# Reordering the first index chunk's start-up: DMA issue order, hi/lo splits shared between ScalarE and VectorE, matmul product order and warm-up length

A Trainium2 kernel in raw Bass, reviewed for correctness before it was run.

## The reference

~~~python
import math
import jax, jax.numpy as jnp
from jax import lax
import numpy as np
D_MODEL = 2048
BATCH = 1
SEQ = 256
DEPTH = 1
HEAD_DIM = 128
A_HEADS = 8
A_WIDTH = A_HEADS * HEAD_DIM
IDX_HEADS = 16
IDX_DIM = 64
TOPK_MAX = 256
B_HEADS = 4
B_WIDTH = B_HEADS * 2 * HEAD_DIM
Q_BLOCK = 128
ROPE_THETA = 10000.0
NORM_EPS = 1e-6
SUBLN_EPS = 1e-5
SPLIT_SIZES = (
    A_WIDTH, A_WIDTH, A_WIDTH, A_WIDTH,
    IDX_HEADS * IDX_DIM, IDX_DIM, IDX_HEADS,
    B_WIDTH, B_WIDTH, B_WIDTH, B_WIDTH,
    D_MODEL, D_MODEL,
)
IN_COLS = sum(SPLIT_SIZES)
kernel_name = 'hybrid_dsa_diffattn_gated_merge'
def rms_norm(x, gain, eps=NORM_EPS):
    xf = x.astype(jnp.float32)
    y = xf * lax.rsqrt(jnp.mean(xf * xf, axis=-1, keepdims=True) + eps)
    return (y * gain.astype(jnp.float32)).astype(x.dtype)
def rope_tables(positions, dim):
    inv_freq = ROPE_THETA ** (-jnp.arange(0, dim, 2, dtype=jnp.float32) / dim)
    ang = positions.astype(jnp.float32)[..., None] * inv_freq
    return jnp.cos(ang), jnp.sin(ang)
def apply_rope(x, cos, sin):
    shape = cos.shape[:2] + (1,) * (x.ndim - 3) + cos.shape[-1:]
    c = cos.reshape(shape).astype(x.dtype)
    s = sin.reshape(shape).astype(x.dtype)
    x1, x2 = jnp.split(x, 2, axis=-1)
    return jnp.concatenate([x1 * c - x2 * s, x2 * c + x1 * s], axis=-1)
def setup_inputs(seed: int = 0) -> dict:
    key = jax.random.key(seed)
    ks = jax.random.split(key, 16)
    f32 = jnp.float32
    x = jax.random.normal(ks[0], (BATCH, SEQ, D_MODEL), f32)
    positions = jnp.broadcast_to(jnp.arange(SEQ, dtype=jnp.int32), (BATCH, SEQ))
    norm_gain = 1.0 + 0.02 * jax.random.normal(ks[1], (DEPTH, D_MODEL), f32)
    w_in = jax.random.normal(ks[2], (DEPTH, D_MODEL, IN_COLS), f32) * D_MODEL ** -0.5
    a_q_gain = 1.0 + 0.02 * jax.random.normal(ks[3], (DEPTH, HEAD_DIM), f32)
    a_k_gain = 1.0 + 0.02 * jax.random.normal(ks[4], (DEPTH, HEAD_DIM), f32)
    b_q_gain = 1.0 + 0.02 * jax.random.normal(ks[5], (DEPTH, HEAD_DIM), f32)
    b_k_gain = 1.0 + 0.02 * jax.random.normal(ks[6], (DEPTH, HEAD_DIM), f32)
    lambda_q1 = 0.1 * jax.random.normal(ks[7], (DEPTH, HEAD_DIM), f32)
    lambda_k1 = 0.1 * jax.random.normal(ks[8], (DEPTH, HEAD_DIM), f32)
    lambda_q2 = 0.1 * jax.random.normal(ks[9], (DEPTH, HEAD_DIM), f32)
    lambda_k2 = 0.1 * jax.random.normal(ks[10], (DEPTH, HEAD_DIM), f32)
    b_subln_gain = 1.0 + 0.02 * jax.random.normal(ks[11], (DEPTH, 2 * HEAD_DIM), f32)
    w_o_a = jax.random.normal(ks[12], (DEPTH, A_WIDTH, D_MODEL), f32) * A_WIDTH ** -0.5
    w_o_b = jax.random.normal(ks[13], (DEPTH, B_WIDTH, D_MODEL), f32) * B_WIDTH ** -0.5
    w_out = jax.random.normal(ks[14], (DEPTH, D_MODEL, D_MODEL), f32) * D_MODEL ** -0.5
    return {'x': x, 'positions': positions, 'norm_gain': norm_gain, 'w_in': w_in,
            'a_q_gain': a_q_gain, 'a_k_gain': a_k_gain, 'b_q_gain': b_q_gain, 'b_k_gain': b_k_gain,
            'lambda_q1': lambda_q1, 'lambda_k1': lambda_k1, 'lambda_q2': lambda_q2, 'lambda_k2': lambda_k2,
            'b_subln_gain': b_subln_gain, 'w_o_a': w_o_a, 'w_o_b': w_o_b, 'w_out': w_out}
def reference(x, positions, norm_gain, w_in, a_q_gain, a_k_gain, b_q_gain, b_k_gain,
              lambda_q1, lambda_k1, lambda_q2, lambda_k2, b_subln_gain, w_o_a, w_o_b, w_out):
    B, S, _ = x.shape
    nb = S // Q_BLOCK
    topk = min(TOPK_MAX, S // 4)
    offsets = np.cumsum(SPLIT_SIZES)[:-1].tolist()
    cos_h, sin_h = rope_tables(positions, HEAD_DIM)
    cos_i, sin_i = rope_tables(positions, IDX_DIM)
    key_idx = jnp.arange(S)
    q_idx_blocks = jnp.arange(S).reshape(nb, Q_BLOCK)
    def to_blocks(t):
        return jnp.swapaxes(t.reshape((B, nb, Q_BLOCK) + t.shape[2:]), 0, 1)
    def from_blocks(t):
        return jnp.swapaxes(t, 0, 1).reshape((B, S) + t.shape[3:])
    for l in range(DEPTH):
        h = rms_norm(x, norm_gain[l])
        proj = jnp.einsum('bsd,dn->bsn', h, w_in[l])
        (qa, ka, va, ga, qi, ki, wi, qb, kb, vb, gb, ma, mb) = jnp.split(proj, offsets, axis=-1)
        qa = apply_rope(rms_norm(qa.reshape(B, S, A_HEADS, HEAD_DIM), a_q_gain[l]), cos_h, sin_h)
        ka = apply_rope(rms_norm(ka.reshape(B, S, A_HEADS, HEAD_DIM), a_k_gain[l]), cos_h, sin_h)
        va = va.reshape(B, S, A_HEADS, HEAD_DIM)
        qi = apply_rope(qi.reshape(B, S, IDX_HEADS, IDX_DIM), cos_i, sin_i)
        ki = apply_rope(ki, cos_i, sin_i)
        wi = wi * (IDX_HEADS ** -0.5 * IDX_DIM ** -0.5)
        def a_block(args):
            qa_b, qi_b, wi_b, t_b = args
            rel = jax.nn.relu(jnp.einsum('bqhd,bsd->bqhs', qi_b, ki).astype(jnp.float32))
            score = jnp.einsum('bqhs,bqh->bqs', rel, wi_b.astype(jnp.float32))
            causal = key_idx[None, :] <= t_b[:, None]
            score = jnp.where(causal[None], score, -jnp.inf)
            _, sel = lax.top_k(score, topk)
            k_sel = jax.vmap(lambda kk, ii: kk[ii])(ka, sel)
            v_sel = jax.vmap(lambda vv, ii: vv[ii])(va, sel)
            s = jnp.einsum('bqhd,bqkhd->bqhk', qa_b, k_sel).astype(jnp.float32) * HEAD_DIM ** -0.5
            valid = (sel <= t_b[None, :, None])[:, :, None, :]
            p = jax.nn.softmax(jnp.where(valid, s, -jnp.inf), axis=-1)
            return jnp.einsum('bqhk,bqkhd->bqhd', p.astype(v_sel.dtype), v_sel)
        oa = lax.map(a_block, (to_blocks(qa), to_blocks(qi), to_blocks(wi), q_idx_blocks))
        oa = from_blocks(oa).reshape(B, S, A_WIDTH)
        lambda_init = 0.8 - 0.6 * math.exp(-0.3 * l)
        lam = (jnp.exp(jnp.sum(lambda_q1[l].astype(jnp.float32) * lambda_k1[l].astype(jnp.float32)))
               - jnp.exp(jnp.sum(lambda_q2[l].astype(jnp.float32) * lambda_k2[l].astype(jnp.float32)))
               + lambda_init)
        qb = apply_rope(rms_norm(qb.reshape(B, S, B_HEADS, 2, HEAD_DIM), b_q_gain[l]), cos_h, sin_h)
        kb = apply_rope(rms_norm(kb.reshape(B, S, B_HEADS, 2, HEAD_DIM), b_k_gain[l]), cos_h, sin_h)
        vb = vb.reshape(B, S, B_HEADS, 2 * HEAD_DIM)
        def b_block(args):
            q_b, t_b = args
            s = jnp.einsum('bqhcd,bshcd->bhcqs', q_b, kb).astype(jnp.float32) * HEAD_DIM ** -0.5
            causal = key_idx[None, :] <= t_b[:, None]
            p = jax.nn.softmax(jnp.where(causal[None, None, None], s, -jnp.inf), axis=-1)
            attn = p[:, :, 0] - lam * p[:, :, 1]
            return jnp.einsum('bhqs,bshe->bqhe', attn.astype(vb.dtype), vb)
        ob = from_blocks(lax.map(b_block, (to_blocks(qb), q_idx_blocks)))
        ob = (rms_norm(ob, b_subln_gain[l], SUBLN_EPS) * (1.0 - lambda_init)).reshape(B, S, B_WIDTH)
        ya = jnp.einsum('bsc,cd->bsd', oa * jax.nn.silu(ga), w_o_a[l])
        yb = jnp.einsum('bsc,cd->bsd', ob * jax.nn.silu(gb), w_o_b[l])
        merged = jax.nn.sigmoid(ma) * ya + jax.nn.sigmoid(mb) * yb
        x = x + jnp.einsum('bsd,de->bse', merged, w_out[l])
    return x
_drawn_inputs = setup_inputs
def setup_inputs(seed=0):
    import zlib
    import numpy as np
    out = dict(_drawn_inputs(seed))
    spreads = {}
    factors = {'norm_gain': 4.18,
     'a_q_gain': 8.0,
     'a_k_gain': 8.0,
     'b_q_gain': 8.0,
     'b_k_gain': 8.0,
     'lambda_k1': 57.728,
     'lambda_q2': 7.039,
     'lambda_k2': 4.773,
     'b_subln_gain': 27.199,
     'lambda_q1': 8.0}
    for name, (base, spread) in spreads.items():
        noise = np.random.default_rng([zlib.crc32(name.encode()), seed]).standard_normal(out[name].shape)
        drawn = base * np.exp(spread * noise) if base else spread * noise
        out[name] = __import__('jax').numpy.asarray(drawn.astype(out[name].dtype))
    for name, factor in factors.items():
        out[name] = (out[name] * factor).astype(out[name].dtype)
    return out
~~~

## The kernel before

This version passed the check below.

Parts that the change does not touch are left out, as marked.

~~~python
from contextlib import ExitStack
import concourse.bass as bass
from concourse import mybir
from concourse.alu_op_type import AluOpType as ALU
ACT = mybir.ActivationFunctionType
F32 = mybir.dt.float32
F32R = mybir.dt.float32r
I32 = mybir.dt.int32
P = 128
D = 2048
S = 256
LAST_PIECES = ((0, slice(0, 512)), (1, slice(0, 256)), (1, slice(256, 512)))
RT = S // P
KT = D // P
HD = 128
IDX_HEADS, IDX_DIM = 16, 64
TOPK = S // 4
A_HEADS, B_HEADS = 8, 4
NORM_EPS, SUBLN_EPS = 1e-6, 1e-5
LAMBDA_INIT = 0.2
SCALE = HD ** -0.5
IDX_SCALE = IDX_HEADS ** -0.5 * IDX_DIM ** -0.5
CW = 512
X_CUTS = (0, 1, 2, 4, 6, 8, 10, 12, 14, 16)
X_FRONT = KT + HD // 2
EARLY = 3
X_OWN_AFTER = ((1, 3), (1, 5), (1, 7), (2, 1))
CK = 8
RING = 4
WARM_UP = 7
KIWI = IDX_DIM + IDX_HEADS
IDX_W = (384, 384, 256 + KIWI)
IDX_BLOCKS = tuple(w // P for w in IDX_W)
A_W = A_HEADS * HD
COL = {}
_at = 0
for _name, _width in (("qa", A_W), ("ka", A_W), ("va", A_W), ("ga", A_W), ("qi", A_W), ("kiwi", KIWI),
                      ("qb", A_W), ("kb", A_W), ("vb", A_W), ("gb", A_W), ("ma", D), ("mb", D)):
    COL[_name] = _at
    _at += _width
IN_COLS = _at
C_QK, C_V, C_G, C_M = 3, 11, 15, 19
C_O = 27
U_O = C_O * CK
U_W = U_O + 8 * 4
U_END = U_W + 4 * CK
C_INDEX = C_V + 1
U_TOPK = (C_INDEX + 4) * CK
U_A = U_TOPK + CK
U_B = U_A + 4 * A_HEADS
U_OGT = U_B + 8 * B_HEADS
assert U_OGT + 16 == U_O
NEG = -1.0e30
MARK = -3.0e38
TWO_PI_1 = 6.28125
TWO_PI_2 = 0.0019350051879882812
TWO_PI_3 = 3.0199159819e-07
ROUND = 12582912.0
PI_BELOW = 3.1415925
HALF_PI = 1.5707963267948966
def chunk_width(c):
    return IDX_W[c] if c < C_QK else CW
def chunk_bank(c):
    return 2 * ((c + 1) % 2)
def build_layer(nc, x, x_columns, positions, w_in, a_q_gain, a_k_gain, b_q_gain, b_k_gain,
# ... lines 66 to 68 left out
    with ExitStack() as ctx:
        place = [-(-nc.sbuf_base // 64) * 64]
        def sb(name, shape, dt=F32, at=None):
            size = 4
            for n in shape[1:]:
# ... lines 74 to 79 left out
        def sem(name):
            return ctx.enter_context(nc.semaphore(name))
# ... lines 82 to 91 left out
        QI, QA, KA, QB, KB = 0, 8, 16, 24, 32
# ... lines 93 to 101 left out
        gainT, freq = xt[:, 0:KT], xt[:, KT:X_FRONT]
        def x_tile(k):
            return xt[:, X_FRONT + k * S:X_FRONT + (k + 1) * S]
        ident = sb("ident", [P, P])
# ... lines 106 to 113 left out
        QB_COLS = 3 * P
# ... lines 115 to 156 left out
        ps = ctx.enter_context(nc.psum_tensor("ps", [P, 8, CW], F32))
# ... lines 158 to 173 left out
        chunk_out, tail_out = sem("chunk_out"), sem("tail_out")
        split_T, split_hi, split_lo = sem("split_T"), sem("split_hi"), sem("split_lo")
        reduced, sin_ready = sem("reduced"), sem("sin_ready")
        index_tables_ready, tables_ready = sem("index_tables_ready"), sem("tables_ready")
# ... lines 178 to 189 left out
        last_pieces, rest_added = sem("last_pieces"), sem("rest_added")
        dve_wrote = sem("dve_wrote")
        block = ctx.enter_context(nc.Block())
        @block.sync
        def _(sp):
            def load_x(j):
                at = slice(X_FRONT + X_CUTS[j] * S, X_FRONT + X_CUTS[j + 1] * S)
                sp.dma_start(xt[:, at], x_columns[:, at]).then_inc(x_landed[j], 16)
            def load_x_own(part):
                r, at = part // 2, slice((part % 2) * (D // 2), (part % 2 + 1) * (D // 2))
                sp.dma_start(x_own[:, r, at], x_rows[:, r, at]).then_inc(x_own_landed[r], 16)
            def load_first(u, j):
                sp.dma_start(raw[:, u, j, 0:IDX_W[0]],
                             w_in[0][(2 * u + j) * P:(2 * u + j + 1) * P, COL["qi"]:COL["qi"] + IDX_W[0]]
                             ).then_inc((raw_first[u], raw_landed[u])[j], 16)
            def load(slot, u, weights, k0, col, width=CW):
                if not isinstance(u, int) or u >= RING:
                    sp.wait_ge(lo_ready, u - (RING - 1))
                src = weights[0][k0 * P:(k0 + 2) * P, bass.ds(col, width)].rearrange("(k p) n -> p k n", p=P)
                sp.dma_start(raw[:, slot, :, 0:width], src).then_inc(raw_landed[slot], 16)
            def load_chunk(c, col, width=CW):
                for i in range(CK):
                    load(i % RING, c * CK + i, w_in, 2 * i, col, width)
            load_first(0, 0)
            load_x(1)
            load_first(0, 1)
            for u in range(1, EARLY):
                load_x(u + 1)
                load_first(u, 0)
                load_first(u, 1)
            for i in range(EARLY, CK):
                load_x(i + 1)
                load(i % RING, i, w_in, 2 * i, COL["qi"], IDX_W[0])
                if i == EARLY:
                    sp.dma_start(pos_i[:, :], positions).then_inc(phases_landed, 16)
            rows = [(gains[:, j], row) for j, row in enumerate((a_q_gain, a_k_gain, b_q_gain, b_k_gain))]
            rows += [(lams[:, j], row) for j, row in enumerate((lambda_q1, lambda_k1, lambda_q2, lambda_k2))]
            rows += [(sub_gain[:, :], b_subln_gain)]
            for c, col in ((1, COL["qi"] + IDX_W[0]), (2, COL["qi"] + IDX_W[0] + IDX_W[1])):
                for i in range(CK):
                    load(i % RING, c * CK + i, w_in, 2 * i, col, IDX_W[c])
                    if (c, i) in X_OWN_AFTER:
                        load_x_own(X_OWN_AFTER.index((c, i)))
                    for to, row in rows[i:i + 1] if c == 2 and i < CK - 1 else rows[i:] if c == 2 else ():
                        sp.dma_start(to, row[0].partition_broadcast(P)).then_inc(consts_landed, 16)
            with sp.Fori(0, 2) as branch:
                with sp.Fori(0, 4) as n:
                    load_chunk(C_QK + branch * 4 + n, branch * COL["qb"] + n * CW)
            for c, name in ((C_V, "va"), (C_V + 2, "vb"), (C_G, "ga"), (C_G + 2, "gb")):
                with sp.Fori(0, 2) as n:
                    load_chunk(n + c, n * CW + COL[name])
            with sp.Fori(0, 8) as n:
                load_chunk(n + C_M, n * CW + COL["ma"])
            def load_projections(n):
                for b, weights in enumerate((w_o_a, w_o_b)):
                    for i in range(4):
                        load(i, n * 8 + (U_O + 4 * b + i), weights, 2 * i, n * CW)
            load_projections(0)
            sp.wait_ge(split_lo, 16)
            sp.dma_start(g[:, :, :], x_rows).then_inc(res_landed, 16)
            with sp.Fori(1, 4) as n:
                load_projections(n)
            with sp.Fori(0, 4) as n:
                for i in range(CK):
                    load(i % RING, n * CK + (U_W + i), w_out, 2 * i, n * CW)
            for n in range(3):
                sp.wait_ge(tail_out, 8 + n + 1)
# ... lines 257 to 266 left out
        def _(pool):
# ... lines 268 to 275 left out
            for start in (0, 2 * P):
                blk = bias_b[:, start:start + P]
                last = nc.gpsimd.affine_select(out=blk, in_=blk, compare_op=ALU.is_ge, fill=NEG, base=0,
                                               pattern=[[-1, P]], channel_multiplier=1)
            last.then_inc(causal_ready, 1)
            wrote = [3]
            def mark(ins):
# ... lines 283 to 287 left out
            def root(out, mean, total, n, width, eps):
                mark(ts(mean, total, 1.0 / n, eps, ALU.mult, ALU.add))
                settle()
                return tt(out, mean, half[:, 0:width], ALU.pow)
            pool.wait_ge(x_landed[0], 16)
            pool.wait_ge(phases_landed, 16)
            mark(nc.gpsimd.tensor_copy(pos_f[:, :], pos_i[:, :]))
# ... lines 295 to 311 left out
            settle()
            tt(absr, turns, red1, ALU.subtract).then_inc(reduced, 1)
            pool.wait_ge(sin_ready, 2)
            mark(ts(nsin_t, sin_t, -1.0, None, ALU.mult))
# ... lines 316 to 326 left out
            for r, (c_r, *s_r) in enumerate(rows):
                for b in range(2):
                    half_b, other = slice(b * 64, b * 64 + 64), slice(64 - b * 64, 128 - b * 64)
                    tt(tab_c[:, :, r, half_b], gains[:, :, half_b],
                       c_r.unsqueeze(1).to_broadcast(half_shape), ALU.mult).then_inc(tables_ready, 1)
                    tt(tab_s[:, :, r, half_b], gains[:, :, other],
                       s_r[b].unsqueeze(1).to_broadcast(half_shape), ALU.mult).then_inc(tables_ready, 1)
            ts(sub_gain[:, :], sub_gain[:, :], 1.0 - LAMBDA_INIT, None, ALU.mult).then_inc(tables_ready, 1)
            for n in range(8):
                pool.wait_ge(h_squares, n + 1)
                root(r_h, ms_h, ss_h, HD, 8, NORM_EPS).then_inc(r_h_ready, 1)
            for h in range(B_HEADS):
                pool.wait_ge(o_squares, h + 1)
                root(r_o, ms_o, ss_o, 2 * HD, RT, SUBLN_EPS).then_inc(r_o_ready, 1)
        @block.tensor
        def _(pe):
            mm = nc.tensor.matmul
            def unit(u, slot, k0, s_hi, s_lo, bank, first, last, width=CW, stop_rows=()):
                w_hi, w_lo = (t[:, slot, :, 0:width] for t in (hi, lo))
                pe.wait_ge(lo_ready, u + 1)
                order = [(j, r) for j in range(2) for r in range(RT)]
                for j, r in order:
                    a_hi = s_hi[:, k0 + j, r * P:(r + 1) * P]
                    a_lo = s_lo[:, k0 + j, r * P:(r + 1) * P]
                    o = ps[:, bank + r, 0:width]
                    mm(o, a_hi, w_hi[:, j], start=first and j == 0, stop=False)
                    mm(o, a_hi, w_lo[:, j], start=False, stop=False)
                    ins = mm(o, a_lo, w_hi[:, j], start=False, stop=j == 1 and (last or r in stop_rows))
                ins.then_inc(unit_done, 1)
            def early_unit(u):
                def products(stationary, moving, j, first=False, last=False):
                    for r in range(RT):
                        ins = mm(ps[:, chunk_bank(0) + r, 0:IDX_W[0]], stationary[:, 2 * u + j, r * P:(r + 1) * P],
                                 moving[:, u % RING, j, 0:IDX_W[0]], start=first, stop=last)
                    return ins
                for j in range(2):
                    pe.wait_ge(hi_first if j == 0 and u < EARLY else hi_ready, u + 1)
                    pe.wait_ge(x_hi_first if j == 0 and u == 0 else split_hi, u + 1)
                    products(hT_hi, hi, j, first=u == 0 and j == 0)
                    pe.wait_ge(x_lo_first if j == 0 and u == 0 else split_lo, u + 1)
                    products(hT_lo, hi, j)
                for j in range(2):
                    pe.wait_ge(lo_first if j == 0 and u == 0 else lo_ready, u + 1)
                    ins = products(hT_hi, lo, j, last=u == CK - 1 and j == 1)
                ins.then_inc(unit_done, 1)
            def w_in_unit(c, i, bank, width=CW):
                if isinstance(c, int) and c == 0:
                    early_unit(i)
                    return
                if i == 0 and (not isinstance(c, int) or c >= 2):
                    pe.wait_ge(chunk_out, c - 1)
                unit(c * CK + i, i % RING, 2 * i, hT_hi, hT_lo, bank, i == 0, i == CK - 1, width)
            def transpose_roped(n, blocks=4):
                pe.wait_ge(rope_done, n + 1)
                if not isinstance(n, int) or n > 0:
                    pe.wait_ge(qkT_ready, n)
                for b in range(blocks):
                    for r in range(RT):
                        o = ps[:, T0 + b // 2, (b % 2) * S + r * P:(b % 2) * S + (r + 1) * P]
                        ins = nc.tensor.transpose(o.bitcast(F32R), roped_r[:, r, b * P:(b + 1) * P], ident_r[:, :])
                if isinstance(n, int) and n == C_QK - 1:
                    for r in range(RT):
                        ins = nc.tensor.transpose(ps[:, T0 + 1, r * P:(r + 1) * P].bitcast(F32R), kr_r[:, r, :], ident_r[:, :])
                ins.then_inc(qk_transposed, 1)
            def transpose_step(rows, bank):
                for b in range(2):
                    for r in range(RT):
                        o = ps[:, bank, b * S + r * P:b * S + (r + 1) * P]
                        ins = nc.tensor.transpose(o.bitcast(F32R), rows(b, r), ident_r[:, :])
                ins.then_inc(split_T, 1)
            def warm_up(count):
                for _ in range(count):
                    mm(ps[:, S0 + 1, 0:P], swapped[:, 0, 0:P], swapped[:, 0, 0:P], start=True, stop=True)
            pe.wait_ge(zeros_ready, 1)
            warm_up(WARM_UP)
            for c in range(C_QK + 2):
                for i in range(CK):
# ... lines 404 to 406 left out
                    if c >= 2 and i == 6:
                        transpose_roped(c - 1, IDX_BLOCKS[c - 1] if c <= C_QK else 4)
                    w_in_unit(c, i, chunk_bank(c), chunk_width(c))
            with pe.Fori(0, 3) as pair:
# ... lines 411 to 446 left out
            for c in range(C_V, C_O):
                for i in range(CK):
# ... lines 449 to 480 left out
                    if u >= U_OGT and i % 2 == 0:
                        n = (u - U_OGT) // 2
                        pe.wait_ge(og_ready, A_HEADS + B_HEADS)
                        if n >= 2:
                            pe.wait_ge(split_lo, 8 + n - 1)
                        transpose_step(lambda b, r: g_r[:, r, (2 * n + b) * P:(2 * n + b + 1) * P], T0 + n % 2)
                    w_in_unit(c, i, chunk_bank(c))
            def merged_step(n, half):
                if half == 0:
                    pe.wait_ge(merged, n + 1)
                pe.wait_ge(split_lo, n * 2 + (16 + half - 1))
                transpose_step(lambda b, r: stage_r[:, r, (2 * half + b) * P:(2 * half + b + 1) * P], T0 + half)
            def projections(n):
                for branch in range(2):
                    for i in range(4):
# ... lines 496 to 498 left out
                        if i == 0 and first:
                            pe.wait_ge(chunk_out, C_O - 1 + branch)
                            pe.wait_ge(split_lo, 8 + 4 * (branch + 1))
                        if i == 0 and not first:
                            pe.wait_ge(tail_out, n * 2 + (branch - 1))
                        unit(n * 8 + (U_O + 4 * branch + i), i, 8 * branch + 2 * i, ogT_hi, ogT_lo, 2 * branch,
                             i == 0, i == 3)
            def last_unit():
                slot = RING - 1
                pe.wait_ge(lo_ready, U_END)
                for n, (r, cols) in enumerate(LAST_PIECES):
                    o = ps[:, 2 + r if n == 0 else S0 + n - 1, cols]
# ... lines 511 to 520 left out
            for n in range(4):
                for i in range(CK):
# ... lines 523 to 526 left out
                    if n == 0 and i in (0, 6, 7):
                        pe.wait_ge(split_lo, {0: 22, 6: 23, 7: 24}[i])
                    if n == 3 and i == CK - 1:
                        last_unit()
# ... lines 531 to 534 left out
        def _(act):
            activation = nc.scalar.activation
            at = slice(0, X_FRONT + X_CUTS[1] * S)
            act.dma_start(xt[:, at], x_columns[:, at]).then_inc(x_landed[0], 16)
            def split_hi_step(t, dst, k0, bank):
                act.wait_ge(split_T, t - 7)
                activation(dst[:, bass.ds(k0, 2), :], ps[:, bank, :].rearrange("p (k s) -> p k s", k=2),
                           ACT.Copy).then_inc(split_hi, 1)
            def x_hi(t):
                for j in range(len(X_CUTS) - 1):
                    if X_CUTS[j] == 2 * t:
                        act.wait_ge(x_landed[j], 16)
                for k in (2 * t, 2 * t + 1):
                    ins = activation(hT_hi[:, k, :], x_tile(k), ACT.Copy, scale=gainT[:, k:k + 1])
                ins.then_inc(split_hi, 1)
            def early_hi(u, j):
                act.wait_ge((raw_first[u], raw_landed[u])[j], 16)
                activation(hi[:, u, j, 0:IDX_W[0]], raw[:, u, j, 0:IDX_W[0]],
                           ACT.Copy).then_inc((hi_first, hi_ready)[j], 1)
            def make_hi(u, slot, turn, width=CW):
                act.wait_ge(raw_landed[slot], turn * 16 + 16)
                if not isinstance(u, int) or u >= RING:
                    act.wait_ge(unit_done, u - (RING - 1))
                activation(hi[:, slot, :, 0:width], raw[:, slot, :, 0:width], ACT.Copy).then_inc(hi_ready, 1)
            def make_hi_ahead(c, i):
                width = chunk_width(c + (i + RING) // CK) if isinstance(c, int) else CW
                make_hi(c * CK + (i + RING), i % RING, c * 2 + (i // RING + 1), width)
            def chunk_to(c, dst, func=ACT.Copy, bank=None, width=CW):
                bank = chunk_bank(c) if bank is None else bank
                act.wait_ge(unit_done, c * CK + CK)
                for r in range(RT):
                    own = isinstance(c, int) and c < C_QK
                    ins = activation(dst(r), ps[:, bank + r, 0:width], func, scale=1.0 if own else rstd[:, r:r + 1])
                if isinstance(c, int) and c == C_QK - 1:
                    for r in range(RT):
                        ins = activation(kst[:, r, :], ps[:, bank + r, width:width + KIWI], func,
                                         scale=rstd[:, r:r + 1])
                ins.then_inc(chunk_out, 1)
            def index_chunk(n):
                if n > 0:
                    act.wait_ge(rope_done, n)
                width = IDX_BLOCKS[n] * P
                chunk_to(n, lambda r: stage[:, r, 0:width], width=width)
            def qk_chunk(n, bank):
                act.wait_ge(rope_done, n)
                chunk_to(n, lambda r: stage[:, r, :], bank=bank)
                act.wait_ge(chunk_out, n + 1)
                for r in range(RT):
                    for h in range(4):
                        at = slice(h * HD, (h + 1) * HD)
                        j = 4 * r + h
                        ins = activation(swapped[:, r, at], stage[:, r, at], ACT.Square,
                                         accum_out=ss_h[:, j:j + 1])
                ins.then_inc(h_squares, 1)
            def qkT_out(n):
                act.wait_ge(qk_transposed, n + 1)
                activation(qkT[:, bass.ds((n - C_QK) * 4 + QA, 4), :],
                           ps[:, T0:T0 + 2, :].rearrange("p a (b s) -> p (a b) s", b=2),
                           ACT.Copy).then_inc(qkT_ready, 1)
            def index_T_out(n):
                act.wait_ge(qk_transposed, n + 1)
                first, blocks = QI + sum(IDX_BLOCKS[:n]), IDX_BLOCKS[n]
                ins = activation(qkT[:, first:first + blocks, :],
                                 ps[:, T0:T0 + 2, :].rearrange("p a (b s) -> p (a b) s", b=2)[:, 0:blocks],
                                 ACT.Copy)
                if n == C_QK - 1:
                    ins = activation(kiT[:, :], ps[:, T0 + 1, 0:S], ACT.Copy)
                ins.then_inc(qkT_ready, 1)
            early_hi(0, 0)
            act.wait_ge(x_landed[0], 16)
            act.wait_ge(x_landed[1], 16)
            activation(hT_hi[:, 1, :], x_tile(1), ACT.Copy, scale=gainT[:, 1:2]).then_inc(split_hi, 1)
            early_hi(0, 1)
            for u in range(1, CK):
                x_hi(u)
                if u < EARLY:
                    early_hi(u, 0)
                    early_hi(u, 1)
                else:
                    make_hi(u, u % RING, u // RING, IDX_W[0])
            for i in range(4, CK):
                if i == CK - 1:
                    act.wait_ge(reduced, 1)
                    activation(sin_t, ang, ACT.Sin).then_inc(sin_ready, 1)
                    activation(cos_t, absr, ACT.Sin, scale=-1.0, bias=HALF_PI).then_inc(sin_ready, 1)
                make_hi_ahead(0, i)
            for c in range(1, C_QK + 2):
                for i in range(CK):
                    if c == 2 and i in (2, 4):
                        r = (i - 2) // 2
                        act.wait_ge(x_own_landed[r], 2 * 16)
                        junk = qkT[:, 8 * (r + 1):8 * (r + 2), :].rearrange("p a b -> p (a b)")
                        ins = activation(junk, x_own[:, r, :], ACT.Square, accum_out=ss_x[:, r:r + 1])
                        if r == RT - 1:
                            ins.then_inc(x_squares, 1)
                    if c == 1 and i == 0:
                        index_chunk(0)
                    if (c, i) == (3, 0):
                        act.wait_ge(rstd_ready, 1)
                    if c >= 2 and i == 0:
                        if c <= C_QK:
                            index_chunk(c - 1)
                        else:
                            qk_chunk(c - 1, chunk_bank(c - 1))
                    if (c, i) == (2, 1):
                        index_T_out(0)
                    if c >= 2 and i == 7:
                        (index_T_out if c <= C_QK else qkT_out)(c - 1)
                    make_hi_ahead(c, i)
            with act.Fori(0, 3) as pair:
                for turn in range(2):
                    c = pair * 2 + (C_QK + 2 + turn)
# ... lines 647 to 652 left out
            def exps(tile, buf, n):
                act.wait_ge(neg_max_ready, tile + 1)
                for t, at in enumerate((slice(0, P), slice(P, QB_COLS))):
                    j = 2 * n + t
# ... lines 657 to 659 left out
            def probsT_out(head, buf):
                act.wait_ge(probsT_psum, head + 1)
                activation(probsT[buf], ps[:, T0 + buf, 0:QB_COLS], ACT.Copy).then_inc(probsT_ready, 1)
            for c in range(C_V, C_O):
                for i in range(CK):
# ... lines 665 to 680 left out
                    if C_INDEX <= c < C_INDEX + 4 and i % 2 == 0:
                        h = 4 * (c - C_INDEX) + i // 2
                        act.wait_ge(idx_scores, h // 4 + 1)
                        if h >= 4:
                            act.wait_ge(idx_added, h - 3)
                        else:
                            act.wait_ge(rope_done, C_V)
                        activation(rel[h % 4], ps[:, T0 + h % 4, 0:QB_COLS], ACT.Relu).then_inc(idx_relu, 1)
                    if U_A <= u < U_B:
# ... lines 690 to 694 left out
                    if U_B <= u < U_OGT:
                        h, step = divmod(u - U_B, 8)
                        if u == U_B:
                            act.wait_ge(lam_sums, 1)
                            activation(lam_e, lam_s, ACT.Exp).then_inc(lam_exps, 1)
                        if step == 0:
# ... lines 701 to 704 left out
                        if step == 5:
                            act.wait_ge(heads_psum, A_HEADS + h + 1)
                            for t in range(RT):
                                ins = activation(masked[t][:, 0:2 * HD], ps[:, S0, t * 2 * HD:(t + 1) * 2 * HD],
                                                 ACT.Square, scale=inv_p[:, t:t + 1], accum_out=ss_o[:, t:t + 1])
                            ins.then_inc(o_squares, 1)
                    if u >= U_OGT and i % 2 == 0:
                        n = (u - U_OGT) // 2
                        split_hi_step(8 + n, ogT_hi, 2 * n, T0 + n % 2)
                        if n >= 1 and n <= 6:
                            act.wait_ge(chunk_out, C_M + n)
                            part = m[:, :, (n - 1) * CW:n * CW]
                            activation(part, part, ACT.Sigmoid).then_inc(gates_ready, 1)
# ... lines 718 to 736 left out
            at = slice(3 * CW + cols.start, 3 * CW + cols.stop)
            act.wait_ge(tail_out, 11 + 2)
            act.dma_start(out_rows[:, r, at], g[:, r, at]).then_inc(out_landed, 16)
        @block.vector
        def _(dve):
# ... lines 742 to 748 left out
            def split_lo_step(t, dst, src_hi, k0, bank):
                dve.wait_ge(split_hi, t + 1)
                tt(dst[:, bass.ds(k0, 2), :], ps[:, bank, :].rearrange("p (k s) -> p k s", k=2),
                   src_hi[:, bass.ds(k0, 2), :].bitcast(F32), ALU.subtract).then_inc(split_lo, 1)
            def x_lo_tile(k):
                return stt(hT_lo[:, k, :], x_tile(k), gainT[:, k:k + 1], hT_hi[:, k, :].bitcast(F32),
                           ALU.mult, ALU.subtract)
            def x_lo(t):
                dve.wait_ge(split_hi, t + 1)
                x_lo_tile(2 * t)
                x_lo_tile(2 * t + 1).then_inc(split_lo, 1)
            def make_lo(u, slot, width=CW):
                dve.wait_ge(hi_ready, u + 1)
                tt(lo[:, slot, :, 0:width], raw[:, slot, :, 0:width], hi[:, slot, :, 0:width].bitcast(F32),
                   ALU.subtract).then_inc(lo_ready, 1)
            def make_lo_ahead(c, i):
                width = chunk_width(c + (i + RING) // CK) if isinstance(c, int) else CW
                make_lo(c * CK + (i + RING), i % RING, width)
            def rope_products(n, width, cos_of, sin_of, rows, cols=CW):
# ... lines 768 to 772 left out
                for r in rows:
                    c_tab = cos_of(r).unsqueeze(1).to_broadcast([P, heads, width])
                    mark(tt(cos_out[:, r], src[:, r], c_tab, ALU.mult))
                    for b in range(2):
                        half_b, other = slice(b * hw, (b + 1) * hw), slice((1 - b) * hw, (2 - b) * hw)
                        s_tab = sin_of(r)[:, half_b].unsqueeze(1).to_broadcast([P, heads, hw])
                        mark(tt(sin_out[:, r, :, half_b], src[:, r, :, other], s_tab, ALU.mult))
            def rope_sum(cols=CW):
                settle()
                tt(roped[:, :, 0:cols], roped[:, :, 0:cols], swapped[:, :, 0:cols], ALU.add).then_inc(rope_done, 1)
            def norm_rope(n, i_tab, step):
                if step == 0:
# ... lines 785 to 787 left out
                    src = stage[:, :, :].rearrange("p r (h d) -> p (r h) d", d=HD)
                    mark(tt(src, src, r_h.unsqueeze(2).to_broadcast([P, 8, HD]), ALU.mult))
                elif step == 1:
                    settle()
                    rope_products(n, HD, lambda r: tab_c[:, bass.ds(i_tab, 1), r, :].squeeze(1),
                                  lambda r: tab_s[:, bass.ds(i_tab, 1), r, :].squeeze(1), range(RT))
                else:
                    rope_sum()
            def index_rope(n, step):
                if step == 0:
                    dve.wait_ge(index_tables_ready, 4 * RT)
                    dve.wait_ge(chunk_out, n + 1)
                    rope_products(n, IDX_DIM, lambda r: tab_ci[:, r, :], lambda r: tab_si[:, r, :], range(RT),
                                  IDX_BLOCKS[n] * P)
                if n == C_QK - 1 and step == 0:
                    mark(tt(k_cos, kst[:, :, 0:IDX_DIM], tab_ci, ALU.mult))
                    for b in range(2):
                        half_b, other = slice(b * 32, b * 32 + 32), slice(32 - b * 32, 64 - b * 32)
                        mark(tt(k_swap[:, :, half_b], kst[:, :, other], tab_si[:, :, half_b], ALU.mult))
                    dve.wait_ge(rstd_ready, 1)
                    for r in range(RT):
                        mark(ts(w_idx[:, r, :], kst[:, r, IDX_DIM:KIWI], rstd[:, r:r + 1], IDX_SCALE,
                                ALU.mult, ALU.mult))
                if n == C_QK - 1 and step == 1:
                    settle()
                    for b in range(2):
                        mark(tt(kr[:, :, b * IDX_DIM:(b + 1) * IDX_DIM], k_cos, k_swap, ALU.add))
                if step == 1:
                    rope_sum(IDX_BLOCKS[n] * P)
            nc.vector.memset(swapped[:, 0, 0:P], 0.0).then_inc(zeros_ready, 1)
            dve.wait_ge(x_landed[0], 16)
            ts(hT_hi[:, 0, :], x_tile(0), gainT[:, 0:1], None, ALU.mult).then_inc(x_hi_first, 1)
            dve.wait_ge(x_hi_first, 1)
            x_lo_tile(0).then_inc(x_lo_first, 1)
            dve.wait_ge(split_hi, 1)
            x_lo_tile(1).then_inc(split_lo, 1)
            for j in range(2):
                dve.wait_ge((hi_first, hi_ready)[j], 1)
                tt(lo[:, 0, j, 0:IDX_W[0]], raw[:, 0, j, 0:IDX_W[0]], hi[:, 0, j, 0:IDX_W[0]].bitcast(F32),
                   ALU.subtract).then_inc((lo_first, lo_ready)[j], 1)
            for u in range(1, CK):
                x_lo(u)
                make_lo(u, u % RING, IDX_W[0])
            for i in range(4, CK):
                make_lo_ahead(0, i)
            for c in range(1, C_QK + 2):
                for i in range(CK):
                    if c == 4 and i == 4:
                        dve.wait_ge(consts_landed, 9 * 16)
                        mark(tt(lam_prod[:, 0], lams[:, 0], lams[:, 1], ALU.mult))
                        mark(tt(lam_prod[:, 1], lams[:, 2], lams[:, 3], ALU.mult))
                        settle()
                        nc.vector.reduce_sum(lam_s, lam_prod, axis=mybir.AxisListType.X).then_inc(lam_sums, 1)
                    start = {1: 4, 2: 2}.get(c, 1)
                    if c <= C_QK and i in (start, start + 1):
                        index_rope(c - 1, i - start)
                    if c == C_QK + 1 and 1 <= i <= 3:
                        norm_rope(c - 1, 0, i - 1)
                    make_lo_ahead(c, i)
            before = wrote[0]
            for_each = 2 * (1 + 6)
            with dve.Fori(0, 3) as pair:
                wrote[0] = pair * for_each + before
                for turn in range(2):
                    c = pair * 2 + (C_QK + 2 + turn)
                    for i in range(CK):
                        if 1 <= i <= 3:
                            norm_rope(c - 1, pair + turn, i - 1)
                        make_lo_ahead(c, i)
            wrote[0] = before + 3 * for_each
            def masked_max(buf, bank, bias, n, tile):
                dve.wait_ge(scores, tile + 1)
                for t, at in enumerate((slice(0, P), slice(P, QB_COLS))):
                    j = 2 * n + t
                    mark(nc.vector.tensor_tensor_reduce(
                        out=masked[buf][:, at], in0=ps[:, bank, at], in1=bias[:, at], scale=1.0, scalar=MARK,
                        op0=ALU.add, op1=ALU.max, accum_out=max_s[:, j:j + 1]))
                settle()
                ts(neg_max[:, 2 * n:2 * n + 2], max_s[:, 2 * n:2 * n + 2], -SCALE, None,
                   ALU.mult).then_inc(neg_max_ready, 1)
            def topk_round():
                tiles = (slice(0, P), slice(P, QB_COLS))
# ... lines 870 to 956 left out
            def add_residual(u, n):
# ... lines 958 to 961 left out
                bank = 2 * (n % 2)
                tt(part, ps[:, bank:bank + 2, :], part, ALU.add).then_inc(tail_out, 1)
            def gate_a(n):
                dve.wait_ge(unit_done, n * 8 + (U_O + 4))
                part = m[:, :, bass.ds(n * CW, CW)]
                tt(part, ps[:, 0:2, :], part, ALU.mult).then_inc(tail_out, 1)
            def gate_b_and_merge(n):
                dve.wait_ge(unit_done, n * 8 + (U_O + 8))
                a_part, b_part = (m[:, :, bass.ds(n * CW + b * D, CW)] for b in range(2))
                tt(b_part, ps[:, 2:4, :], b_part, ALU.mult).then_inc(tail_out, 1)
                dve.wait_ge(tail_out, n * 2 + 2)
                dve.wait_ge(split_T, n * 2 + 8)
                tt(stage[:, :, :], a_part, b_part, ALU.add).then_inc(merged, 1)
            def merged_lo(n, half):
                t = n * 2 + half
# ... lines 977 to 1006 left out
            part = g[:, 1, 3 * CW:4 * CW]
            tt(part, ps[:, 3, :], part, ALU.add).then_inc(rest_added, 1)
            for n, (r, cols) in enumerate(LAST_PIECES):
                dve.wait_ge(last_pieces, n + 1)
                if n == 1:
                    dve.wait_ge(rest_added, 1)
                part = g[:, r, 3 * CW + cols.start:3 * CW + cols.stop]
                tt(part, ps[:, 2 + r if n == 0 else S0 + n - 1, cols], part, ALU.add).then_inc(tail_out, 1)
_INS = ["x", "x_columns", "positions", "w_in", "a_q_gain", "a_k_gain", "b_q_gain", "b_k_gain",
        "lambda_q1", "lambda_k1", "lambda_q2", "lambda_k2", "b_subln_gain", "w_o_a", "w_o_b", "w_out"]
def kernel(**inputs):
# ... lines 1018 to 1030 left out
    for name in _INS:
        a = _np.ascontiguousarray(laid_out[name] if name in laid_out else inputs[name])
        arrays[f"in_{name}"] = a
        args.append(nc.dram_tensor(f"in_{name}", a.shape, _mybir.dt.from_np(a.dtype), kind="ExternalInput").ap())
    args.append(nc.dram_tensor("out_0", (1, S, D), _mybir.dt.from_np(_np.dtype("float32")),
# ... lines 1036 to 1039 left out
~~~

## The change

The change shortens the start of the kernel, where the first weight units and the columns of x arrive together. Weights are now issued and split before the matching x tiles. TensorE runs both products that need only the high part of x before those that need its low part. For unit 1 the scaled high parts of x are shared: ScalarE makes tile 2 and VectorE makes tile 3, and the finer "first" semaphores are extended to this unit. One more warm-up matmul fills the wait.

~~~diff
--- before.py
+++ after.py
@@ -26,9 +26,9 @@
 EARLY = 3
 X_OWN_AFTER = ((1, 3), (1, 5), (1, 7), (2, 1))
 CK = 8
 RING = 4
-WARM_UP = 7
+WARM_UP = 8
 KIWI = IDX_DIM + IDX_HEADS
 IDX_W = (384, 384, 256 + KIWI)
 IDX_BLOCKS = tuple(w // P for w in IDX_W)
 A_W = A_HEADS * HD
@@ -213,14 +213,14 @@
             load_first(0, 0)
             load_x(1)
             load_first(0, 1)
             for u in range(1, EARLY):
-                load_x(u + 1)
                 load_first(u, 0)
                 load_first(u, 1)
+                load_x(u + 1)
             for i in range(EARLY, CK):
+                load(i % RING, i, w_in, 2 * i, COL["qi"], IDX_W[0])
                 load_x(i + 1)
-                load(i % RING, i, w_in, 2 * i, COL["qi"], IDX_W[0])
                 if i == EARLY:
                     sp.dma_start(pos_i[:, :], positions).then_inc(phases_landed, 16)
             rows = [(gains[:, j], row) for j, row in enumerate((a_q_gain, a_k_gain, b_q_gain, b_k_gain))]
             rows += [(lams[:, j], row) for j, row in enumerate((lambda_q1, lambda_k1, lambda_q2, lambda_k2))]
@@ -360,15 +360,16 @@
                                  moving[:, u % RING, j, 0:IDX_W[0]], start=first, stop=last)
                     return ins
                 for j in range(2):
                     pe.wait_ge(hi_first if j == 0 and u < EARLY else hi_ready, u + 1)
-                    pe.wait_ge(x_hi_first if j == 0 and u == 0 else split_hi, u + 1)
+                    pe.wait_ge(x_hi_first if j == 0 and u < 2 else split_hi, u + 1)
                     products(hT_hi, hi, j, first=u == 0 and j == 0)
-                    pe.wait_ge(x_lo_first if j == 0 and u == 0 else split_lo, u + 1)
-                    products(hT_lo, hi, j)
                 for j in range(2):
-                    pe.wait_ge(lo_first if j == 0 and u == 0 else lo_ready, u + 1)
-                    ins = products(hT_hi, lo, j, last=u == CK - 1 and j == 1)
+                    pe.wait_ge(lo_first if j == 0 and u < 2 else lo_ready, u + 1)
+                    products(hT_hi, lo, j)
+                for j in range(2):
+                    pe.wait_ge(x_lo_first if j == 0 and u < 2 else split_lo, u + 1)
+                    ins = products(hT_lo, hi, j, last=u == CK - 1 and j == 1)
                 ins.then_inc(unit_done, 1)
             def w_in_unit(c, i, bank, width=CW):
                 if isinstance(c, int) and c == 0:
                     early_unit(i)
@@ -605,14 +606,18 @@
             act.wait_ge(x_landed[1], 16)
             activation(hT_hi[:, 1, :], x_tile(1), ACT.Copy, scale=gainT[:, 1:2]).then_inc(split_hi, 1)
             early_hi(0, 1)
             for u in range(1, CK):
-                x_hi(u)
                 if u < EARLY:
                     early_hi(u, 0)
                     early_hi(u, 1)
                 else:
                     make_hi(u, u % RING, u // RING, IDX_W[0])
+                if u == 1:
+                    act.wait_ge(x_landed[2], 16)
+                    activation(hT_hi[:, 2, :], x_tile(2), ACT.Copy, scale=gainT[:, 2:3]).then_inc(x_hi_first, 1)
+                else:
+                    x_hi(u)
             for i in range(4, CK):
                 if i == CK - 1:
                     act.wait_ge(reduced, 1)
                     activation(sin_t, ang, ACT.Sin).then_inc(sin_ready, 1)
@@ -814,21 +819,31 @@
                         mark(tt(kr[:, :, b * IDX_DIM:(b + 1) * IDX_DIM], k_cos, k_swap, ALU.add))
                 if step == 1:
                     rope_sum(IDX_BLOCKS[n] * P)
             nc.vector.memset(swapped[:, 0, 0:P], 0.0).then_inc(zeros_ready, 1)
+            def early_lo(u, j):
+                dve.wait_ge((hi_first, hi_ready)[j], u + 1)
+                tt(lo[:, u, j, 0:IDX_W[0]], raw[:, u, j, 0:IDX_W[0]], hi[:, u, j, 0:IDX_W[0]].bitcast(F32),
+                   ALU.subtract).then_inc((lo_first, lo_ready)[j], 1)
             dve.wait_ge(x_landed[0], 16)
             ts(hT_hi[:, 0, :], x_tile(0), gainT[:, 0:1], None, ALU.mult).then_inc(x_hi_first, 1)
+            early_lo(0, 0)
+            early_lo(0, 1)
             dve.wait_ge(x_hi_first, 1)
             x_lo_tile(0).then_inc(x_lo_first, 1)
             dve.wait_ge(split_hi, 1)
             x_lo_tile(1).then_inc(split_lo, 1)
-            for j in range(2):
-                dve.wait_ge((hi_first, hi_ready)[j], 1)
-                tt(lo[:, 0, j, 0:IDX_W[0]], raw[:, 0, j, 0:IDX_W[0]], hi[:, 0, j, 0:IDX_W[0]].bitcast(F32),
-                   ALU.subtract).then_inc((lo_first, lo_ready)[j], 1)
-            for u in range(1, CK):
+            early_lo(1, 0)
+            early_lo(1, 1)
+            dve.wait_ge(x_landed[2], 16)
+            ts(hT_hi[:, 3, :], x_tile(3), gainT[:, 3:4], None, ALU.mult).then_inc(split_hi, 1)
+            dve.wait_ge(x_hi_first, 2)
+            x_lo_tile(2).then_inc(x_lo_first, 1)
+            dve.wait_ge(split_hi, 2)
+            x_lo_tile(3).then_inc(split_lo, 1)
+            for u in range(2, CK):
+                make_lo(u, u % RING, IDX_W[0])
                 x_lo(u)
-                make_lo(u, u % RING, IDX_W[0])
             for i in range(4, CK):
                 make_lo_ahead(0, i)
             for c in range(1, C_QK + 2):
                 for i in range(CK):
~~~

## The check

The check is the build for the chip, then a run in the instruction-level simulator with its race detector on. The run must end, and the outputs must be finite and agree with the reference within bounds. The ways it can end:

A. it passes
B. a data race: two accesses to the same memory (SBUF, PSUM or DRAM) that nothing orders, a PSUM bank conflict among them
C. a semaphore race: a wait that different increments can meet, or an increment or clear that is not ordered with a wait and can change what the wait sees
D. deadlock or hang: instructions wait on each other for ever, whether the build finds the cycle, the simulator stops, or the run times out
E. NaN or inf turns up in an output or on the way
F. wrong values: finite, but they differ from the reference by more than the check allows
G. a read of memory that was never written or still holds another tile's data, or an access out of bounds
H. the build refuses the kernel: no space, an operand or instruction that the hardware rules do not allow, or a check of the builder such as low-precision accumulation
I. the chip stops the program with an error

## The review, before the run

**Product order in `early_unit`.** `start` is still set only on the first `hT_hi` by `hi` product of unit 0, once per bank. `stop` moves to `products(hT_lo, hi, j, last=...)`, which now comes last. `unit_done` rides on the final matmul, so it covers the reads of `hi`, `lo`, `hT_hi` and `hT_lo`. This is safe.

**DMA order and deadlock.**
- `load(i % RING, i, ...)` now precedes `load_x(i + 1)`, so from i=4 each x load sits behind a `lo_ready >= i - 3` wait.
- i=4 needs `early_lo(0, 1)`.
- i=5 needs `early_lo(1, 1)`, which sits behind x tiles 0 and 1.
- i=6 needs `make_lo(2)`, behind tiles 2 and 3 from `load_x(2)`.
- i=7 needs `make_lo(3)`, behind `x_lo(2)` and so `load_x(3)`.
- All these loads are issued earlier. On ScalarE, `make_hi(4)` to `make_hi(7)` need `unit_done` 1 to 4, and those units need only x pieces already issued. No cycle was found.

**Weight semaphores.** `hi_first` and `hi_ready` are raised only by ScalarE; `lo_first` and `lo_ready` only by VectorE. PE's `u < 2` on `lo_first` matches the two `early_lo(u, 0)` calls, and unit 2 uses `lo_ready >= 3`. Reuse of `raw`, `hi` and `lo` slots is guarded as before.

**Totals.** `split_hi` and `split_lo` still end at 8 after the x phase, so the later waits (`t + 1`, 16, 22 to 24) keep their meaning. `x_hi_first` and `x_lo_first` end at 2.

**Numerics and layout.** Tile 3 is made by the same `ts` form as tile 0. Reordering the sums is harmless, and the eighth warm-up matmul repeats an existing one.

**Who increments `x_hi_first`.** Before, only VectorE did. Now VectorE raises it for tile 0 and ScalarE raises it for tile 2, with `activation(hT_hi[:, 2, :], ...).then_inc(x_hi_first, 1)`.
- Up to that point ScalarE waits only on DMA semaphores: `raw_first[0]`, `x_landed[0]`, `x_landed[1]`, `raw_landed[0]`, `raw_first[1]`, `raw_landed[1]`, `x_landed[2]`.
- SP issues all of those transfers without waiting on VectorE.
- So nothing orders ScalarE's increment after VectorE's. PE's `x_hi_first >= 1` for unit 0 and VectorE's own `dve.wait_ge(x_hi_first, 1)` can be met by tile 2 while tile 0 is unwritten.

**Who increments `split_hi`.** ScalarE raises it for tile 1, VectorE for tile 3, then ScalarE again in `x_hi(2)`.
- The first pair is ordered by `dve.wait_ge(split_hi, 1)`.
- The second pair is not. After tile 2 ScalarE runs `early_hi(2, 0)`, `early_hi(2, 1)` and `x_hi(2)`, waiting on `raw_first[2]`, `raw_landed[2]` and `x_landed[3]` only.
- Meanwhile VectorE must finish four `early_lo` steps and two `x_lo_tile` steps before its tile 3 `ts`.
- The value 2 can therefore mean "tiles 4 and 5 are done, tile 3 is not". PE's `split_hi >= 2` for unit 1, j=1 and VectorE's `dve.wait_ge(split_hi, 2)` before `x_lo_tile(3)` would then pass too early. VectorE reading its own previous output needs that wait, since the Trainium skill's VectorE page says program order alone does not make a same-engine read-after-write safe.

In a typical run the DMA times may give the intended order and correct numbers. The race detector, however, looks at what is ordered, and here two engines raise one counter with nothing between them. The earlier version used `x_hi_first` for VectorE and `split_hi` for ScalarE in this phase, which avoided this.

The place that deserves least trust is the pair of shared counters `x_hi_first` and `split_hi` around tiles 2 and 3. The early passage would also be a data race on `hT_hi`, but the ambiguous wait is the more direct finding.

Chances: A 7%, B 7%, C 82%, D 1%, E 0.5%, F 1%, G 1%, H 0.5%, I 0%.

Forecast: C

## The result

The version failed with a semaphore race.

~~~text
SemaphoreRace: Activation (I-4431) increments semaphore 131:x_hi_first from 1 to 2 and is not ordered after PE (I-908)'s wait for it >= 1, which can be met by DVE (I-5596) (incremented it to 1) and also by this update: on hardware the wait may pass after either.
~~~

## The repair

A later version passed the same check. Against the failing version:

~~~diff
--- before.py
+++ after.py
@@ -163,19 +163,19 @@
         raw_landed = [sem(f"raw_landed_{i}") for i in range(RING)]
         res_landed = sem("res_landed")
         out_landed = sem("out_landed")
         ident_ready, ident_made = sem("ident_ready"), sem("ident_made")
         causal_ready = sem("causal_ready")
         pool_wrote = sem("pool_wrote")
         hi_ready, lo_ready, unit_done = sem("hi_ready"), sem("lo_ready"), sem("unit_done")
         raw_first = [sem(f"raw_first_{i}") for i in range(EARLY)]
         hi_first, lo_first = sem("hi_first"), sem("lo_first")
-        x_hi_first, x_lo_first = sem("x_hi_first"), sem("x_lo_first")
+        x_hi_first, x_lo_first = [sem(f"x_hi_first_{u}") for u in range(2)], sem("x_lo_first")
         zeros_ready = sem("zeros_ready")
         chunk_out, tail_out = sem("chunk_out"), sem("tail_out")
         split_T, split_hi, split_lo = sem("split_T"), sem("split_hi"), sem("split_lo")
         reduced, sin_ready = sem("reduced"), sem("sin_ready")
         index_tables_ready, tables_ready = sem("index_tables_ready"), sem("tables_ready")
         lam_sums, lam_exps = sem("lam_sums"), sem("lam_exps")
         x_squares, rstd_ready = sem("x_squares"), sem("rstd_ready")
         h_squares, r_h_ready, rope_done = sem("h_squares"), sem("r_h_ready"), sem("rope_done")
         qk_transposed, qkT_ready = sem("qk_transposed"), sem("qkT_ready")
@@ -355,19 +355,22 @@
                 ins.then_inc(unit_done, 1)
             def early_unit(u):
                 def products(stationary, moving, j, first=False, last=False):
                     for r in range(RT):
                         ins = mm(ps[:, chunk_bank(0) + r, 0:IDX_W[0]], stationary[:, 2 * u + j, r * P:(r + 1) * P],
                                  moving[:, u % RING, j, 0:IDX_W[0]], start=first, stop=last)
                     return ins
                 for j in range(2):
                     pe.wait_ge(hi_first if j == 0 and u < EARLY else hi_ready, u + 1)
-                    pe.wait_ge(x_hi_first if j == 0 and u < 2 else split_hi, u + 1)
+                    if j == 0 and u < 2:
+                        pe.wait_ge(x_hi_first[u], 1)
+                    else:
+                        pe.wait_ge(split_hi, u + 1)
                     products(hT_hi, hi, j, first=u == 0 and j == 0)
                 for j in range(2):
                     pe.wait_ge(lo_first if j == 0 and u < 2 else lo_ready, u + 1)
                     products(hT_hi, lo, j)
                 for j in range(2):
                     pe.wait_ge(x_lo_first if j == 0 and u < 2 else split_lo, u + 1)
                     ins = products(hT_lo, hi, j, last=u == CK - 1 and j == 1)
                 ins.then_inc(unit_done, 1)
             def w_in_unit(c, i, bank, width=CW):
@@ -608,20 +611,22 @@
             early_hi(0, 1)
             for u in range(1, CK):
                 if u < EARLY:
                     early_hi(u, 0)
                     early_hi(u, 1)
                 else:
                     make_hi(u, u % RING, u // RING, IDX_W[0])
                 if u == 1:
                     act.wait_ge(x_landed[2], 16)
-                    activation(hT_hi[:, 2, :], x_tile(2), ACT.Copy, scale=gainT[:, 2:3]).then_inc(x_hi_first, 1)
+                    activation(hT_hi[:, 2, :], x_tile(2), ACT.Copy, scale=gainT[:, 2:3]).then_inc(x_hi_first[1], 1)
                 else:
+                    if u == 2:
+                        act.wait_ge(split_hi, 2)
                     x_hi(u)
             for i in range(4, CK):
                 if i == CK - 1:
                     act.wait_ge(reduced, 1)
                     activation(sin_t, ang, ACT.Sin).then_inc(sin_ready, 1)
                     activation(cos_t, absr, ACT.Sin, scale=-1.0, bias=HALF_PI).then_inc(sin_ready, 1)
                 make_hi_ahead(0, i)
             for c in range(1, C_QK + 2):
                 for i in range(CK):
@@ -819,30 +824,30 @@
                         mark(tt(kr[:, :, b * IDX_DIM:(b + 1) * IDX_DIM], k_cos, k_swap, ALU.add))
                 if step == 1:
                     rope_sum(IDX_BLOCKS[n] * P)
             nc.vector.memset(swapped[:, 0, 0:P], 0.0).then_inc(zeros_ready, 1)
             def early_lo(u, j):
                 dve.wait_ge((hi_first, hi_ready)[j], u + 1)
                 tt(lo[:, u, j, 0:IDX_W[0]], raw[:, u, j, 0:IDX_W[0]], hi[:, u, j, 0:IDX_W[0]].bitcast(F32),
                    ALU.subtract).then_inc((lo_first, lo_ready)[j], 1)
             dve.wait_ge(x_landed[0], 16)
-            ts(hT_hi[:, 0, :], x_tile(0), gainT[:, 0:1], None, ALU.mult).then_inc(x_hi_first, 1)
+            ts(hT_hi[:, 0, :], x_tile(0), gainT[:, 0:1], None, ALU.mult).then_inc(x_hi_first[0], 1)
             early_lo(0, 0)
             early_lo(0, 1)
-            dve.wait_ge(x_hi_first, 1)
+            dve.wait_ge(x_hi_first[0], 1)
             x_lo_tile(0).then_inc(x_lo_first, 1)
             dve.wait_ge(split_hi, 1)
             x_lo_tile(1).then_inc(split_lo, 1)
             early_lo(1, 0)
             early_lo(1, 1)
             dve.wait_ge(x_landed[2], 16)
             ts(hT_hi[:, 3, :], x_tile(3), gainT[:, 3:4], None, ALU.mult).then_inc(split_hi, 1)
-            dve.wait_ge(x_hi_first, 2)
+            dve.wait_ge(x_hi_first[1], 1)
             x_lo_tile(2).then_inc(x_lo_first, 1)
             dve.wait_ge(split_hi, 2)
             x_lo_tile(3).then_inc(split_lo, 1)
             for u in range(2, CK):
                 make_lo(u, u % RING, IDX_W[0])
                 x_lo(u)
             for i in range(4, CK):
                 make_lo_ahead(0, i)
             for c in range(1, C_QK + 2):
~~~

## Why

**The fault.** The change turns `x_hi_first` into a counter with two writers.

- VectorE raises it when tile 0 of `hT_hi` is written: `ts(hT_hi[:, 0, :], x_tile(0), gainT[:, 0:1], None, ALU.mult).then_inc(x_hi_first, 1)`.
- ScalarE raises it when tile 2 is written: `activation(hT_hi[:, 2, :], x_tile(2), ACT.Copy, scale=gainT[:, 2:3]).then_inc(x_hi_first, 1)`.

TensorE reads it by count: `pe.wait_ge(x_hi_first if j == 0 and u < 2 else split_hi, u + 1)`. For unit 0, j=0 this is a wait for 1, meant to say that tile 0 exists.

Nothing places ScalarE's increment after VectorE's. Up to that line ScalarE waits only on `raw_first`, `raw_landed` and `x_landed` semaphores. Those transfers are issued by SP and by ScalarE itself (`x_landed[0]`) before SP reaches any `lo_ready` wait, since `load` waits only from u = RING = 4. So either write could bring the counter to 1.

The message says this. In the run the order was the intended one: DVE took the counter to 1 and Activation took it from 1 to 2. The checker objects because PE's wait for 1 could also have been met by Activation's update.

**A second place of the same form.** `split_hi` gets 1 from ScalarE (tile 1), then 1 from VectorE (tile 3), then 1 from ScalarE in `x_hi(2)`. VectorE's increment follows the first through `dve.wait_ge(split_hi, 1)`. The third is not ordered after VectorE's. A value of 2 may then mean tiles 4 and 5 rather than tile 3, and PE's wait for 2 in unit 1 and VectorE's `dve.wait_ge(split_hi, 2)` both rely on it. The message does not name this one.

**The repair.**

- `x_hi_first` becomes two semaphores, one per unit. Each has one increment from one engine, and TensorE waits with `pe.wait_ge(x_hi_first[u], 1)`. A wait for tile 0 can now be met only by tile 0's write. This removes the reported race and cures it.
- `dve.wait_ge(x_hi_first[0], 1)` gives VectorE's wait before `x_lo_tile(0)` the same cure. The old wait for 1 there was ambiguous too.
- `dve.wait_ge(x_hi_first[1], 1)` replaces a wait for 2 that was already sound, because only two increments existed. It follows from the split.
- `if u == 2: act.wait_ge(split_hi, 2)` holds ScalarE before `x_hi(2)` until tile 3 has been counted. It orders the third `split_hi` increment after the second and cures the second place. It has no part in the reported message. It adds no cycle: VectorE's tile 3 needs from ScalarE only the `x_landed[0]` transfer and `hi_first`, `hi_ready` and `split_hi` steps that ScalarE issued earlier, and the repaired version passed.

The repair leaves the DMA order, the order of the three products, `WARM_UP` and `early_lo` as the change made them. None of them is needed as a cause. `x_lo_first` stays shared by both units and is harmless, because only VectorE raises it.

**What is not settled.** The two parts of the repair were not run apart. That the checker would have stopped at `split_hi` with only `x_hi_first` split is read from the code, not run. No output of the failing version is shown, so whether its numbers were right is also open.

## On a chip

It could do harm: if ScalarE's tile 2 were counted first, TensorE could use tile 0 of `hT_hi` before it is written, and a late tile 3 could be passed over through `split_hi` in the same way, giving wrong values with no error. This rests on the code and on the tool's words "on hardware the wait may pass after either". In the simulated run the `x_hi_first` increments came in the intended order, and how likely the other order is on a chip is not shown.

## The review in hindsight

The forecast was right, and the named cause is the one in the message. The deciding step was to ask which engine raises each counter before and after the change ("Before, only VectorE did. Now VectorE raises it for tile 0 and ScalarE raises it for tile 2"). The review then listed every wait ScalarE passes before its increment and found none that depends on VectorE. Doing the same for `split_hi` found the second place, which the repair also closes although the message does not name it.

One small slip: "SP issues all of those transfers without waiting on VectorE" includes `x_landed[0]`, which ScalarE issues itself with `act.dma_start(xt[:, at], x_columns[:, at])`. That transfer does not wait on VectorE either, so the conclusion is unchanged.

## What to carry to other kernels

When work is moved from one engine to another, list for every semaphore which engines now raise it. For each wait for less than the total of the increments, check that the count cannot be reached without the item it stands for: that one engine's compute instructions make all the increments in order, or that each engine's increment waits for the one before. DMAs issued from one engine are not ordered in this way. Where two engines must report and a wait asks for less than the total of their increments, give each item its own semaphore or add a wait that orders one increment after the other; the repaired version did one of each and passed. A run in which the increments happen to come in the intended order does not clear the kernel, as the message here shows.
